# A change to a kernel

A Trainium2 kernel in raw Bass. Each change is traced through the code before it is run; then its result is given, and at the end why.

## The inputs

From the reference program:

~~~python
D_MODEL = 1024
BATCH = 1
SEQ = 1024
DEPTH = 1
N_MEM = 256
A_HEADS = 4
A_HEAD_DIM = 64
A_V_DIM = 2 * A_HEAD_DIM
B_GROUPS = ((128, 1), (512, 4), (2048, 16))
B_HEADS_PER_GROUP = 4
B_HEAD_DIM = 128
C_HEADS = 4
C_HEAD_DIM = 128
N_BRANCHES = 3
BRANCH_WIDTH = 512
D_FF = -(-8 * D_MODEL // (3 * 256)) * 256
Q_BLOCK = 128
EPS = 1e-6
ALIBI_MAX_BIAS = 8.0
A_QK_COLS = A_HEADS * 2 * A_HEAD_DIM
A_V_COLS = A_HEADS * A_V_DIM
B_COLS = len(B_GROUPS) * B_HEADS_PER_GROUP * B_HEAD_DIM
C_Q_COLS = C_HEADS * C_HEAD_DIM
IN_SIZES = (A_QK_COLS, A_QK_COLS, A_V_COLS, B_COLS, B_COLS, B_COLS, C_Q_COLS)
D_IN = sum(IN_SIZES)
DEPTH_2 = 2
MEM_LEN = 256
HEAD_DIM = 64
N_MIX_HEADS = D_MODEL // HEAD_DIM
N_MEM_HEADS = 4
N_TOK_HEADS = N_MIX_HEADS - N_MEM_HEADS
TOK_WIDTH = N_TOK_HEADS * HEAD_DIM
MEM_WIDTH = N_MEM_HEADS * HEAD_DIM
MIX_WIDTH = TOK_WIDTH + MEM_WIDTH
Q_LORA = 384
KV_LORA = 256
QK_NOPE = 64
QK_ROPE = 32
V_DIM = HEAD_DIM
QK_DIM = QK_NOPE + QK_ROPE
CONV_W = 4
def setup_inputs(seed=0):
    out = dict(first_inputs(seed))
    for name, value in second_inputs(seed + 1).items():
        if name != "x":
            out[name + "_2"] = value
    return out
def setup_inputs(seed=0):
    import zlib
    import numpy as np
    out = dict(_drawn_inputs(seed))
    spreads = {}
    factors = {'norm_mix': 3.367,
     'b_gate': 8.0,
     'a_q_norm': 5.952,
     'a_k_norm': 6.366,
     'a_lambda_k1': 8.0,
     'a_lambda_q2': 8.0,
     'a_subln': 6.578,
     'b_q_norm': 8.0,
     'b_k_norm': 8.0,
     'mem_norm': 8.0,
     'c_q_norm': 8.0,
     'c_k_norm': 8.0,
     'norm_ffn': 3.95,
     'mem_2': 3.108,
     'mla_q_norm_2': 8.0,
     'mla_w_uq_2': 2.713,
     'mla_kv_norm_2': 8.0,
     'lru_conv_b_2': 6.271,
     'lru_b_rgate_2': 64.0,
     'lru_b_igate_2': 64.0,
     'w_mem_kv_2': 2.995,
     'ln_g_2': 3.972,
     'ln_b_2': 3.506}
    for name, (base, spread) in spreads.items():
        noise = np.random.default_rng([zlib.crc32(name.encode()), seed]).standard_normal(out[name].shape)
        drawn = base * np.exp(spread * noise) if base else spread * noise
        out[name] = __import__('jax').numpy.asarray(drawn.astype(out[name].dtype))
    for name, factor in factors.items():
        out[name] = (out[name] * factor).astype(out[name].dtype)
    return out
~~~

## The kernel

This version passes the check below. Parts that the changes do not touch are left out, as marked.

~~~python
import math
from contextlib import ExitStack
import numpy as np
import concourse.bass as bass
from concourse import mybir
from concourse.alu_op_type import AluOpType as ALU
F = mybir.dt.float32
R = mybir.dt.float32r
I32 = mybir.dt.int32
ACT = mybir.ActivationFunctionType
AX = mybir.AxisListType
T = 1024
EPS = 1e-6
LAMBDA_INIT = 0.8 - 0.6 * math.exp(-0.3 * 0)
ALPHA = 4.0 ** 0.25
NEG = -1e30
A_TAB = 385
B_TAB = (256, 384, 384)
A_SLOPES = [2.0 ** (-2.0 * (h + 1)) for h in range(4)]
A_FILL = ((0, 8, 11), (8, 8, 12), (16, 8, 12), (24, 8, 8))
GATE_ORDER = (0, 2, 1)
# ... lines 22 to 28 stand in the diff
def weight_plan():
    plan, extra = [], {}
    def add(*parts):
        plan.append(list(parts))
    for c in range(4):
        add(("w_mem_kv", 0, 8, [(256 * c, 256)]))
    for c in range(2):
        add(("w_in", 0, 8, [(6144 + 256 * c, 256)]))
    for part in ("qk0", "v0", "qk1", "qk2", "v2", "qk3"):
        h = int(part[-1])
        if part[0] == "v":
            add(("w_in", 0, 8, [(1024 + 128 * h, 256)]))
        else:
            add(("w_in", 0, 8, [(128 * h, 128), (512 + 128 * h, 128)]))
    def heads_b(g, j):
        o = (g * 4 + j) * 128
        add(("w_in", 0, 8, [(1536 + o, 128), (3072 + o, 128)]))
    heads_b(0, 0)
    for j in range(4):
        heads_b(1, j)
        if j == 0:
            add(("w_in", 0, 8, [(4608, 256)]))
        heads_b(2, j)
        add(("w_in", 0, 8, [(4608 + (4 + j) * 128, 128), (4608 + (8 + j) * 128, 128)]))
        if j < 3:
            heads_b(0, j + 1)
        if j == 1:
            add(("w_in", 0, 8, [(4608 + 256, 256)]))
    for g in GATE_ORDER:
        for d in range(8):
            add(("w_gate", 0, 8, [(g * 1024 + d * 128, 128)]), ("w_branch", g * 512, 4, [(d * 128, 128)]))
    for c in range(4):
        if c % 2:
            extra[len(plan)] = c // 2
        add(("w_out", c % 2 * 512, 4, [(c // 2 * 512, 512)]))
    f0 = 0
    for nf in FFN_PARTS:
        for f in range(f0, f0 + nf):
            add(("w_ffn_gate", 0, 8, [(f * 128, 128)]), ("w_ffn_up", 0, 8, [(f * 128, 128)]))
# ... lines 68 to 82 left out
    for c in range(4):
        if c >= 2:
            extra[len(plan)] = c - 2
        add(("w_out_2", c % 2 * 512, 4, [(c // 2 * 512, 512)]))
# ... lines 87 to 90 left out
    for c in range(4):
        if c >= 2:
            extra[len(plan)] = c - 2
        add(("w_out_2", 1024 + c % 2 * 512, 4, [(c // 2 * 512, 512)]))
# ... lines 95 to 98 left out
def col_layout():
    at = 0
    for name, n in (("a_q_norm", 1), ("a_k_norm", 1), ("a_subln", 1), ("b_q_norm", 1), ("b_k_norm", 1),
                    ("c_q_norm", 1), ("c_k_norm", 1), ("b_gate", 24), ("lam", 256), ("q_norm", 384),
                    ("kv_norm", 256), ("conv_w", 24), ("conv_b", 6), ("b_r", 6), ("b_i", 6), ("lru_lam", 6),
# ... lines 104 to 113 left out
        self.full, self.read, self.before = (filled, use), (drained, use), (drained, use - 1)
# ... lines 115 to 140 left out
        self.e, self.seen, self.step, self.steps, self.last = e, {}, step, 0, (step, 0)
    def wait_ge(self, sem, value):
        if self.seen.get(sem.name, 0) < value:
            self.seen[sem.name] = value
            self.e.wait_ge(sem, value)
# ... lines 146 to 148 left out
    def sig(self, signal):
        self.last = signal
        return signal[0]
    def inner(self):
        self.steps += 1
        self.last = (self.step, self.steps)
        return self.step
def build(nc, d):
# ... lines 157 to 162 left out
    with ctx:
# ... lines 164 to 168 left out
        def signal(name, by=1):
            counted[name] = counted.get(name, 0) + by
            return (semaphore(name), counted[name])
        work = []
        def emit(kind, r=None):
            work.append((kind, r))
        BASE = 16512
        KB = 1024
# ... lines 177 to 207 left out
        def col(name, i=0, n=None):
            o, m = COLS[name]
            return cols[:, o + i:o + i + (m if n is None else n)]
        def load(name, dst, src, *after):
            r = Rec()
            r.dst, r.src, r.after, r.landed = dst, src, flat(*after), signal("ld_" + name, 16)
            emit("load", r)
            return r.landed
# ... lines 216 to 242 left out
        def w_split():
# ... lines 244 to 250 left out
            by_pool = i >= POOL_FROM and plan[i][0][0] in POOL_SPLITS or \
                (*plan[i][0][:2], plan[i][0][3][0][0]) in POOL_ROWS
# ... lines 253 to 342 left out
        t_ident = load("ident", ident[:, :], d["ident"])
# ... lines 344 to 354 left out
        def row_T(src, t, ready, dst=None, unmix=False):
# ... lines 356 to 361 left out
            for q0 in range(0, nk, 4):
                nb = min(4, nk - q0)
                r = Rec()
                r.src, r.nb, r.ready, r.place = src[:, q0 * 128:(q0 + nb) * 128], nb, flat(ready), TB.take()
                r.hi, r.lo = hi_t[:, q0:q0 + nb, cut], lo_t[:, q0:q0 + nb, cut]
# ... lines 367 to 377 left out
        t_m = [load(f"mem{t}", min_[t][:, :], d["mem"][t * 128:(t + 1) * 128, :]) for t in range(2)]
        t_gbm = load("gbm", gbm[:, :], d["mem_norm_b"])
        w_load()
        t_cols = load("cols", cols[:, :], d["cols"])
        t_x = {t: load(f"x{t}", xin[t][:, :], mixed_rows(d["x"], t)) for t in range(2)}
        t_gb1 = load("gb1", gb1[:, :], d["norm_mix_b"])
        w_load()
        t_x.update({t: load(f"x{t}", xin[t][:, :], mixed_rows(d["x"], t)) for t in range(2, 8)})
# ... lines 386 to 497 left out
        def evac(place, dsts, *free):
            r = Rec()
            r.place, r.dsts, r.free = place, dsts, flat(*free)
            emit("evac", r)
            return place.read
        class Att:
# ... lines 504 to 508 left out
            def scores(self, *us):
# ... lines 510 to 515 left out
                jobs = [(u, comp) for u in us for comp in u.comps]
# ... lines 517 to 520 left out
            def scored(self, jobs):
                mxs = [u.kept[0] if u.kept else stat(len(comp.pieces)) for u, comp in jobs]
                at_ = [comp.col for _, comp in jobs]
                for p in range(len(jobs[0][1].pieces)):
                    g = Rec()
                    g.parts = []
                    for x, (u, comp) in enumerate(jobs):
                        q, rhs, bias = comp.pieces[p]
                        r = Rec()
                        r.u, r.place, r.bias = u, self.sb.take(), bias
                        r.blocks = list(zip(q, rhs)) if isinstance(q, list) else [(q, rhs)]
# ... lines 532 to 539 left out
                for x, (u, comp) in enumerate(jobs):
                    mx, r = mxs[x], g.parts[x]
                    np_ = mx.shape[-1]
                    x_ = Rec()
                    x_.u, x_.e, x_.scored, x_.mx = u, u.E[:, comp.col:at_[x]], r.place.read, mx
                    if u.kept:
                        x_.den = u.kept[1]
                    elif not self.paired:
                        x_.den = stat(1)
                    elif u.mate:
                        x_.den = u.mate.den2[:, 1:2]
                    else:
                        u.den2 = stat(2)
                        x_.den = u.den2[:, 0:1]
                    x_.nm = mx if np_ == 1 else stat(1)
                    if np_ > 1:
                        x_.scored = signal("row_max")
                    x_.many = np_ > 1
                    x_.done = signal("exp")
                    emit("exp", x_)
                    u.dens.append(x_.den)
                    u.exps.append(x_.done)
# ... lines 562 to 578 left out
            def probs(self, u):
# ... lines 580 to 583 left out
                for q0 in range(0, nb, step):
                    r = Rec()
                    r.u, r.q0, r.k, r.place, r.ready = u, q0, min(step, nb - q0), TB.take(), u.e_ready
# ... lines 587 to 606 left out
            def steps(self, units, lag_t, fill=None, fill_n=0, lag_v=1):
                n = len(units)
                for i in range(n + lag_t + lag_v + 1):
                    qk_early()
                    unit = lambda k: units[k] if 0 <= k < n else None
                    last = unit(i - lag_t - lag_v)
# ... lines 613 to 616 left out
                    scored = [unit(i)]
                    if self.together and self.paired:
                        scored = [unit(i), unit(i + 1)] if i % 2 == 0 else [None]
                    turns = [stage(*us) for stage, us in ((self.scores, scored), (self.probs, [unit(i - lag_t)]), (self.combine, [unit(i - 1)])) if us[0]]
# ... lines 621 to 630 left out
                    valued = unit(i - lag_t - lag_v)
# ... lines 632 to 636 left out
                    last = unit(i - lag_t - lag_v - 1)
# ... lines 638 to 642 left out
        def unit(comps, ready, scale, nblk, ew, V, post, finish, btok=None, vready=(), v_at=None):
            u = Rec()
            u.comps, u.ready, u.scale, u.nblk, u.ew, u.V = comps, ready, scale, nblk, ew, V
            u.post, u.finish, u.btok, u.vready, u.v_at = post, finish, flat(btok), list(vready), v_at
            u.ocol, u.mate, u.begin, u.after, u.later, u.oT_free, u.og = 0, None, None, None, None, [], None
            u.kept, u.scored, u.cuts = None, None, [(128 * k, 128) for k in range(nblk)]
            return u
        def comp(col_, pieces):
            c = Rec()
            c.col, c.pieces = col_, pieces
            return c
# ... lines 654 to 683 left out
        for c in range(2):
            ch = Chunk()
            def ev(t, p, c=c):
                qk_evac(t, p, 128, [(ckT[:, 2 * c + s, t * 128:(t + 1) * 128], col("c_k_norm"), None) for s in range(2)],
# ... lines 688 to 700 left out
        def projC(c):
            ch = Chunk()
            def ev(t, p):
                qk_evac(t, p, 128, [(cqT[:, 2 * c + s, t * 128:(t + 1) * 128], col("c_q_norm"), None) for s in range(2)],
# ... lines 705 to 712 left out
        t_tabA = load("tabA", atab[:, 0:4 * A_TAB], d["tabA"], mT[0].full, mT[1].full)
        t_outC = []
        units = []
        for h in range(4):
            for qt in range(8):
                u = unit([comp(0, [(cqT[:, h, qt * 128:(qt + 1) * 128], ckT[:, h, :], None)])],
                         lambda h=h: [fin_ck[3], fin_cq[7 if h < 2 else 15]], 128 ** -0.5, 2, 128,
                         [cV[:, k, h * 128:(h + 1) * 128] for k in range(2)], post_plain, fin_T, vready=[fin_cv[-1]])
                u.oT = coT[:, h, qt * 128:(qt + 1) * 128]
# ... lines 722 to 748 left out
        def projA(h):
            ch = Chunk()
            def ev(t, p):
                cut = slice(t * 128, (t + 1) * 128)
                qk_evac(t, p, 64, [(aq[h % 2][:, cut], aq_gain[:, h:h + 1], lambda: a_scored(h - 2)),
                                   (ak[h % 2][:, cut], col("a_k_norm"), None)],
# ... lines 755 to 774 left out
        def projB(g, j):
            ch = Chunk()
            def ev(t, p):
# ... lines 778 to 781 left out
                qk_evac(t, p, 128, [(dst[0], col("b_q_norm"), lambda: heads_free(g, j)), (dst[1], col("b_k_norm"), lambda: heads_free(g, j))],
# ... lines 783 to 848 left out
        def key_order(qt):
            r, i = qt // 2, qt % 2
            return [(r + m) % 4 for m in range(4)], [A_TAB * m + 129 - 128 * i - (r + m >= 4) for m in range(4)]
        for h in range(4):
            for qt in range(8):
                q, k, tb = aq[h % 2], ak[h % 2], atab
                res, at_ = key_order(qt)
                cut = slice(qt * 128, (qt + 1) * 128)
                comps = []
                for c in range(2):
                    half = slice(64 * c, 64 * c + 64)
                    pieces = []
                    for p in (0, 2):
                        step = at_[p + 1] - at_[p]
                        bias = tb[:, at_[p]:at_[p] + 2 * step].rearrange("p (g c) -> p g c", g=2)[:, :, 0:256]
                        pieces.append(([q[half, cut]] * 2, [k[half, 256 * x:256 * x + 256] for x in res[p:p + 2]], bias))
                    comps.append(comp(T * c, pieces))
                u = unit(comps, lambda h=h: [a_fin[h], t_tabA], A_SLOPES[h], 8, 128,
                         [aV[h % 3][:, 2 * x + y, :] for x in res for y in range(2)], post_norm, fin_T,
                         v_at=lambda h=h: a_vfin[h // 2])
                u.oT, u.og, u.oT_free = aoT[:, qt * 128:(qt + 1) * 128], subln8, oA_free[qt // 4]
                a_units.append(u)
                if qt % 4 == 3:
                    u.after = lambda fin, h=h, hf=qt // 4: store_half(h, hf, fin)
# ... lines 873 to 894 left out
        def gates():
            for g in GATE_ORDER:
                first = g == GATE_ORDER[0]
                def split_out():
                    for c in range(4):
                        r = Rec()
                        r.src, r.hi, r.lo = orw[:, c, :], ohi[:, c, :], olo[:, c, :]
                        r.free = flat(gm["load"][c // 2], b_read, gm["branch"])
# ... lines 903 to 905 left out
                    if g != GATE_ORDER[-1]:
                        nxt = GATE_ORDER[GATE_ORDER.index(g) + 1]
                        gm["load"] = [load(f"out{nxt}", orw[:, c:c + 2, :], d["outs"][nxt][:, c:c + 2, :],
# ... lines 909 to 957 left out
        def near_stats(j):
            near_kept[j] = store("stat", d["stat"][j].rearrange("a (t p) -> p a t", p=128), n_stat[:, :, :],
                                 b_units[16 * j + 7].exps, scattered=True)
            far_at[j] = load("stat", n_far[:, :, :].rearrange("p a (i r) -> p a i r", i=2),
                             d["stat"][j].rearrange("a (i p r) -> p a i r", i=2, r=4), near_kept[j], b_wts.get((j - 1, 1)))
        def b_weights(j, i):
# ... lines 964 to 972 left out
            w_at[j, i] = load("bw", bW[:, :].rearrange("p (a s) -> p a s", a=2), d["bw"][j, i:i + 1].broadcast_to((128, 2, 512)), w_kept[-1],
# ... lines 974 to 989 left out
        def near_unit(j, t):
# ... lines 991 to 993 left out
            V = [v0[0:64, 1024:1152] if t == 0 else v0[:, 128 * t - 64:128 * t + 64],
                 v0[0:64, 1152:1280] if t == 7 else v0[:, 128 * t + 64:128 * t + 192]]
            u = unit([comp(0, [(bq[0][:, 128 * t:128 * t + 128], bk[0][:, k0:k1], btab[j % 2][:, o:o + k1 - k0])])],
# ... lines 997 to 1004 left out
        def far_unit(j, i, r):
# ... lines 1006 to 1008 left out
            u = unit([comp(0, [([bq[1][:, qc], bq[2][:, qc]], [bk[1][:, kc], bk[2][:, kc]], far)])],
# ... lines 1010 to 1022 left out
        def load_table(j):
            t_tab = load(f"tabB{j % 2}", btab[j % 2][:, :], d["tabB"][j], b_units[16 * j - 17].exps if j > 1 else a_done)
# ... lines 1025 to 1035 left out
        def b_fills():
# ... lines 1037 to 1056 left out
            gm["load"] = [load("out0", orw[:, 0:2, :], d["outs"][0][:, 0:2, :], t_outA, b_units[55].s_full)]
            for n in range(12):
                if n == 8:
                    gm["load"].append(load("out0", orw[:, 2:4, :], d["outs"][0][:, 2:4, :], t_outA, b_units[63].s_full))
# ... lines 1061 to 1074 left out
        t_x1 = {t: load(f"xb{t}", x1[:, t, :], mixed_rows(d["x"], t), osp, gm["branch"]) for t in range(8)}
# ... lines 1076 to 1082 left out
        def row_tiles(chunks, lhs, blocks, add, finish, by_block=False, eager=True):
            w_eager[0] = eager
            def some(t, p, cs_, todo, n):
                nk = 8 // len(cs_)
                for x, ch in enumerate(cs_):
# ... lines 1088 to 1136 left out
        t_gbf = load("gbf", gbf[:, :], d["norm_ffn_b"], mix_read)
# ... lines 1138 to 1173 left out
        for nf in FFN_PARTS:
# ... lines 1175 to 1202 left out
            if f0 < 22:
# ... lines 1204 to 1213 left out
                if f0 == 18:
                    m2r = rest("m2r", [8, 256], F, 32 * KB)
                    t_m2 = load("mem2", m2r[:, :, :], d["mem2T"], m)
# ... lines 1217 to 1256 left out
        cs = rest("cs", [8, 16], F, 84 * KB)
        sn = rest("sn", [8, 16], F, 84 * KB + 512)
# ... lines 1259 to 1263 left out
        t_pos = load("pos", pos[:, :], d["pos"], scr_free)
# ... lines 1265 to 1268 left out
        def z_row(t):
            rr = []
            for o, n, name in ((0, 384, "q_norm"), (384, 256, "kv_norm")):
# ... lines 1272 to 1274 left out
                r.out, r.gain, r.free = r.src, col(name), []
# ... lines 1276 to 1304 left out
        emit("kr")
# ... lines 1306 to 1312 left out
        def gate_half(ch, s, w0, hf, parts, *free):
# ... lines 1314 to 1316 left out
            for a, b in zip(parts, parts[1:]):
# ... lines 1318 to 1341 left out
        def inh(name, shape, dtype, off):
            assert off + 4 * int(np.prod(shape)) <= 64 * KB
            return at(name, shape, dtype, H + off)
        mq = inh("mq", [8, 192], F, 0)
        mqT = [[inh(f"mqT{z_}{s}", [T], F, (6 + 8 * z_ + 4 * s) * KB) for s in range(2)] for z_ in range(2)]
        mkT = [[inh(f"mkT{z_}{s}", [T], F, (22 + 8 * z_ + 4 * s) * KB) for s in range(2)] for z_ in range(2)]
        mV = [inh(f"mV{i}", [8, 128], F, (38 + 4 * i) * KB) for i in range(2)] + [rest("mV2", [8, 128], F, 72 * KB)]
        mE = [inh(f"mE{i}", [T], F, (46 + 4 * i) * KB) for i in range(2)] + [rest("mE2", [T], F, 76 * KB)]
# ... lines 1350 to 1352 left out
        nE = [inh(f"nE{i}", [256], F, (46 + i) * KB) for i in range(4)]
        nPT = [inh(f"nPT{i}", [256], F, (54 + i) * KB) for i in range(4)]
        mPT = [inh(f"mPT{i}", [T], F, (54 + 4 * i) * KB) for i in range(2)] + [rest("mPT2", [T], F, 80 * KB)]
        mO = [inh(f"mO{i}", [128], F, 62 * KB + 512 * i) for i in range(2)]
        def post_pair(self, u):
            u.g_ready = flat(g_tok[u.strip])
            emit("pair_mul", u)
            u.fin = u.v_place.read
        def pair_units(qt, strip, make):
            us = []
            for s in range(2):
                u = make(s)
                u.strip = strip
                u.gate = gT[:, strip, qt * 128:(qt + 1) * 128]
                if s:
                    u.mate = us[0]
                us.append(u)
            return us
        def mem_units(kvl, *ready):
            us = []
            for p in range(2):
                for qt in range(8):
                    us += pair_units(qt, 6 + p, lambda s: unit(
                        [comp(0, [(qm[64 * s:64 * s + 64, p, qt * 128:(qt + 1) * 128], kvl[64 * s:64 * s + 64, 0, p, :], None)])],
                        lambda: list(ready), 64 ** -0.5, 2, 64,
                        [kvl[:, 1, k, (2 * p + s) * 64:(2 * p + s) * 64 + 64] for k in range(2)], post_pair, None,
                        vready=ready))
            return us
        mem_us = mem_units(kv[0], kv_tok[0], qm_tok)
        attG = Att([x[:, :] for x in gE], [x[:, :] for x in gPT], [x[:, :] for x in gO], SB2, OB2, together=True, paired=True)
        for s_ in (attG.E, attG.PT, attG.O):
            s_.free = [[z_last, kr_done] for _ in s_.bufs]
        attG.run(mem_us[:24], lag_t=2, lag_v=2, fill=first_gates(), fill_n=1)
        u = mem_us[23]
        for m in gate_strips(2, (0, 8), u.fin, u.v_full, u.exps[-1], u.s_full):
            pass
        h_free = [m]
        attN = Att([x[:, :] for x in nE], [x[:, :] for x in nPT], [x[:, :] for x in mO], SB2, OB2, together=True, paired=True)
        for s_ in (attN.E, attN.PT, attN.O):
            s_.free = [list(h_free) for _ in s_.bufs]
        pairs, n_done = [], []
        def kr_turns():
# ... lines 1395 to 1401 stand in the diff
            return flat(h_free, pairs[p - 2][-1].s_full if p >= 2 else None)
        def set_v(p):
# ... lines 1404 to 1411 stand in the diff
            qpair = (chi[:, 0:3, :], clo[:, 0:3, :])
            cpair = (chi[:, 3:5, :], clo[:, 3:5, :])
            for t0 in range(0, 8, 2):
                b = DB.take()
                for t in (t0, t0 + 1):
                    mm3(b, b.ps[:, (t - t0) * 192:(t - t0) * 192 + 192], views(qpair, sl(t * 128, 128)),
                        views(ch.part(0), slice(0, 192)), 3, ch.split, c_ready[0], last=t > t0)
# ... lines 1419 to 1427 stand in the diff
                evac(b, [(mkT[z_][s][0:64, cut], b.ps[64 * s:64 * s + 64, :]) for s in range(2)], set_q(p))
                yield
            for s in range(2):
                for t0 in (0, 4):
                    q = Rec()
                    q.place, q.rotated, q.free = DB.take(), r.done, set_q(p)
                    q.src = [mq[:, t0 + j, s * 96:s * 96 + 96] for j in range(4)]
                    q.dst = mqT[z_][s][0:96, t0 * 128:t0 * 128 + 512]
                    emit("mq_turn", q)
                    yield
            q_turned[0] = [q.place.full]
            p_fin[p] = q.place.read
            for t0 in range(0, 8 if p % 2 == 0 else 0, 2):
                b = DB.take()
                for t in (t0, t0 + 1):
                    m = mm3(b, b.ps[:, (t - t0) * 256:(t - t0 + 1) * 256], views(cpair, sl(t * 128, 128)),
                            views(ch.part(2), slice(0, 256)), 2, ch.split, last=t > t0)
                bv = b.ps[:, :].rearrange("p (t c) -> p t c", t=2)
                p_vfin[p] = p_vfin[p + 1] = evac(
                    b, [(mV[(p + x_) % 3][:, t0:t0 + 2, :], bv[:, :, 128 * x_:128 * x_ + 128]) for x_ in range(2)], set_v(p))
                yield
            ch.done(m)
        proj0, kr_places = proj(0), []
        def first_proj():
            for n in range(4):
                yield next(proj0)
            for place in kr_turns():
                kr_places.append(place)
# ... lines 1456 to 1466 stand in the diff
            s_.free = [[h_free, n_done] for _ in s_.bufs]
        for p in range(6):
            us = []
            for qt in (7, 6, 5, 4, 3, 2, 1, 0):
                def make(s, p=p, qt=qt):
                    z_ = p % 2
                    pieces = []
                    for k0 in range(0, qt + 1, 4):
                        n = min(4, qt + 1 - k0)
# ... lines 1476 to 1482 stand in the diff
            pairs.append(us)
        def fills_m():
            for p in range(1, 6):
                for n in range(1 if p % 2 == 0 else 3):
                    yield
                yield from proj(p)
                for n in range(1 if p % 2 == 0 else 3):
                    yield
        us = [u for pair in pairs for u in pair]
        y_rows = {}
        def y_split(hf, ks, free_of):
            for k in ks:
                y_rows[k, hf] = split_half(gT, 0.5 / ALPHA, k, hf, free_of(k))
        m_steps = attM.steps(us, lag_t=2, fill=fills_m(), fill_n=1, lag_v=2)
        for i, _ in enumerate(m_steps):
            if i - len(us) in (0, 1, 2):
                y_split(0, [i - len(us)], lambda k: [pairs[k][-1].fin, us[-1].s_full, pairs[4][-1].v_full, q_turned[0]])
        c_dead = us[-1].v_full
        m_fin = us[-1].fin
        w_eager[0] = False
        DB = DB_ALL
        lng = rest("lng", [T], F, 64 * KB)
        lnb = rest("lnb", [T], F, 68 * KB)
        lsq = rest("lsq", [T], F, 16 * KB)
        lcen = rest("lcen", [T], F, 20 * KB)
        def out_ln(layer, res, t_res, made, free, after):
            order = (0, 1, 2, 3, 4, 6, 7, 5)
            t_g = load(f"lng{layer}", lng[:, :], d["ln_g_b"][layer], free)
            t_b = load(f"lnb{layer}", lnb[:, :], d["ln_b_b"][layer], free)
            chunks = four_chunks()
            chunks[0]()
            read = lambda *ks: [y_rows[k, hf] for k in ks for hf in range(2)]
            open_extra(f"ln{layer}", 0, 72 * KB, 80 * KB, free)
            y_split(1, (0, 1, 2, 3), made)
            open_extra(f"ln{layer}", 1, 0, 8 * KB, read(0, 1, 2, 3))
            y_split(1, (6, 7, 4, 5), made)
            sums = {}
            def add(t, j, p):
# ... lines 1521 to 1541 left out
        t_rx2 = {t: load(f"x2b{t}", x1b[:, t, :], d["x2"][t * 128:(t + 1) * 128, :], x2_free(), c_dead) for t in range(8)}
        h_free = [us[-1].v_full, us[-1].fin]
# ... lines 1544 to 1549 left out
        made_of = lambda k: [mem_us[-1].fin if k > 5 else pairs[k][-1].fin, h_free]
# ... lines 1551 to 1555 left out
        for hf in range(2):
# ... lines 1557 to 1576 left out
        t_lw = load("lruw", lw[:, :, :, :], d["lruw"], free1, ln_tok[7])
        t_kv1b = load("kv1b", kv[0][:, :, :, :], d["kv1"], t_kv1, o2_last)
# ... lines 1579 to 1583 left out
        attL = Att([x[:, :] for x in lE] + [col("q_norm", 0, 256)], [x[:, :] for x in lPT] + [col("lam"), col("q_norm", 256, 256)],
# ... lines 1585 to 1605 left out
        y_made = lambda k: [mem_us[-1].fin if k > 5 else g_tok[k], h_free]
# ... lines 1607 to 1609 left out
        for s in range(6):
# ... lines 1611 to 1634 left out
            if s == 5:
                h_free = [m]
# ... lines 1637 to 1662 left out
        t_rh1 = {t: load(f"h1b{t}", x1b[:, t, :], d["h1"][:, t, :], h1_st[7], l_dead) for t in range(8)}
# ... lines 1664 to 1672 left out
        def _(e):
            w = Waits(e, None)
            for kind, r in work:
# ... lines 1676 to 1678 left out
                elif kind == "load":
# ... lines 1680 to 1687 left out
        def _(e):
# ... lines 1689 to 1704 left out
            for kind, r in work:
# ... lines 1706 to 1739 left out
                elif kind == "prob":
                    w.wait_ge(*r.place.before)
                    w.wait_each(r.ready)
                    for j, (o, n) in enumerate(r.u.cuts[r.q0:r.q0 + r.k]):
# ... lines 1744 to 1774 left out
                elif kind == "kr_turn":
                    w.wait_ge(*r.place.before)
                    w.wait_ge(*r.rotated)
                    turn(r.place, [kr96[:, r.q0 + j, :] for j in range(4)], 96).then_inc(r.place.full[0], 1)
# ... lines 1779 to 1788 left out
        def _(e):
            w = Waits(e, semaphore("act_step"))
            for kind, r in work:
# ... lines 1792 to 1823 left out
                elif kind == "evac":
                    w.wait_ge(*r.place.full)
                    w.wait_each(r.free)
                    for x, (dst, src) in enumerate(r.dsts):
                        w.wait_ge(*w.last)
                        a = e.activation(dst, src, ACT.Copy)
                        a.then_inc(w.sig(r.place.read) if x == len(r.dsts) - 1 else w.inner(), 1)
# ... lines 1831 to 1840 left out
                elif kind == "prob" and not r.by_dve:
# ... lines 1842 to 1844 left out
                    dst = r.u.PT[:, r.q0 * 128:(r.q0 + r.k) * 128]
# ... lines 1846 to 1872 left out
                    w.wait_ge(*r.diff)
                    e.activation(r.w[1], r.w[1], ACT.Exp).then_inc(w.sig(r.ratio), 1)
                elif kind == "gate_tanh":
                    w.wait_ge(*w.last)
                    w.wait_ge(*r.gate.full)
                    w.wait_each(r.t_free)
                    e.activation(r.t[:, :], r.gate.ps[:, :], ACT.Tanh, scale=0.5, bias=r.bias).then_inc(w.sig(r.gate.read), 1)
                elif kind == "rows_split":
                    w.wait_ge(*w.last)
                    w.wait_each(r.free)
                    e.activation(r.hi, r.src, ACT.Copy, scale=r.scale).then_inc(w.sig(r.hi_done), 1)
                elif kind == "silu":
                    w.wait_ge(*w.last)
                    w.wait_ge(*r.gate.full)
                    w.wait_each(r.t_free)
                    e.activation(r.t[:, :], r.gate.ps[:, :], ACT.Tanh, scale=0.5).then_inc(w.sig(r.tanh), 1)
                    w.wait_ge(*w.last)
                    w.wait_ge(*r.up.read)
                    w.wait_each(r.f_free)
                    e.activation(r.hi, r.t[:, :], ACT.Copy, scale=0.5).then_inc(w.sig(r.hi_done), 1)
                elif kind == "m2_split":
                    w.wait_ge(*w.last)
                    w.wait_ge(*t_m2)
                    e.activation(m2h[:, :, :], m2r[:, :, :], ACT.Copy).then_inc(w.sig(m2_hi), 1)
                elif kind == "rope":
                    w.wait_ge(*w.last)
                    w.wait_ge(*ang_done)
                    w.wait_each(rope_free)
                    e.activation(sn[:, :, :], rt[2][:, :, :], ACT.Sin).then_inc(w.inner(), 1)
                    w.wait_ge(*w.last)
                    e.activation(cs[:, :, :], rt[3][:, :, :], ACT.Sin).then_inc(w.sig(t_rope), 1)
                elif kind == "gate_strip":
                    w.wait_ge(*w.last)
                    w.wait_ge(*r.place.full)
                    w.wait_each(r.free)
                    e.activation(r.o, r.place.ps[:, :], ACT.Tanh, scale=0.5).then_inc(w.sig(r.tanh), 1)
                elif kind == "kr_turn":
                    w.wait_ge(*r.place.full)
                    w.wait_each(r.free)
# ... lines 1912 to 1918 stand in the diff
                    w.wait_each(r.free)
                    e.activation(r.dst, r.place.ps[0:96, :], ACT.Copy).then_inc(w.sig(r.place.read), 1)
                elif kind == "ln_stats":
                    w.wait_ge(*w.last)
                    w.wait_ge(*r.mean)
                    w.wait_each(r.free)
                    e.activation(lsq[:, :], r.r, ACT.Square, bias=r.sum0, accum_out=r.ss).then_inc(w.sig(r.summed), 1)
                elif kind == "lru_small":
                    w.wait_ge(*w.last)
                    w.wait_ge(*lz_ab)
                    e.activation(ex, ab, ACT.Exp, scale=-1.0).then_inc(w.sig(lz_ex), 1)
                elif kind == "lru_gate":
                    w.wait_ge(*w.last)
                    w.wait_ge(*r.place.full)
                    w.wait_each(r.free)
                    w.wait_ge(*t_lm)
                    e.activation(r.dst, r.place.ps[:, :], ACT.Tanh, scale=0.5, bias=r.bias).then_inc(w.sig(r.place.read), 1)
                elif kind == "decay_exp":
                    s = slice(r.s, r.s + 1)
                    w.wait_ge(*w.last)
                    w.wait_ge(*t_lm)
                    e.activation(av[:, :], rg[:, :], ACT.Exp, scale=ab[:, s], bias=ab[:, s]).then_inc(w.sig(r.a_done), 1)
                    w.wait_ge(*w.last)
                    e.activation(tv[:, :], rg[:, :], ACT.Tanh, scale=lm[:, s], bias=lm[:, s]).then_inc(w.sig(r.t_done), 1)
                elif kind == "decay_root":
                    w.wait_ge(*w.last)
                    e.activation(tv[:, :], tv[:, :], ACT.Sqrt, scale=0.25).then_inc(w.sig(r.root), 1)
        @block.vector
        def _(e):
            w = Waits(e, semaphore("dve_step"))
            def inner(make):
                w.wait_ge(*w.last)
                make().then_inc(w.inner(), 1)
            def lo_of(r, src):
                e.tensor_tensor(r.lo, src, r.hi.bitcast(F), ALU.subtract).then_inc(w.sig(r.lo_done), 1)
            def rotate(x1_, x2_, o1, o2, w1_, w2_, done):
                for out, a, b in ((w1_[0], x1_, cs), (w1_[1], x2_, sn), (w2_[0], x1_, sn), (w2_[1], x2_, cs)):
                    w.wait_ge(*w.last)
                    e.tensor_tensor(out, a, b[:, :, :], ALU.mult).then_inc(w.inner(), 1)
                w.wait_ge(*w.last)
                e.tensor_tensor(o1, w1_[0], w1_[1], ALU.subtract).then_inc(w.inner(), 1)
                w.wait_ge(*w.last)
                e.tensor_tensor(o2, w2_[0], w2_[1], ALU.add).then_inc(w.sig(done) if done else w.inner(), 1)
            def angles():
# ... lines 1963 to 1965 left out
                pb = posf[:, :].rearrange("p (t o) -> p t o", o=1).broadcast_to((128, 8, 16))
                fb = col("inv_freq").rearrange("p (o c) -> p o c", o=1).broadcast_to((128, 8, 16))
# ... lines 1968 to 1972 left out
                for out, shift in ((rt[2][:, :, :], 0.0), (rt[3][:, :, :], 0.25)):
                    inner(lambda: e.tensor_scalar(k, a, 1.0 / (2.0 * math.pi), shift, ALU.mult, ALU.add))
                    inner(lambda: e.tensor_scalar(k, k, MAGIC, None, ALU.add))
                    inner(lambda: e.tensor_scalar(k, k, MAGIC, None, ALU.subtract))
                    for c_, src in zip(TWO_PI_PARTS, (a, out, out)):
                        inner(lambda: e.scalar_tensor_tensor(out, k, -c_, src, ALU.mult, ALU.add))
                    if shift:
                        inner(lambda: e.tensor_scalar(out, out, 0.5 * math.pi, None, ALU.add))
# ... lines 1981 to 1983 left out
            def lru_consts():
                w.wait_each(lru_free)
                inner(lambda: e.tensor_scalar(lm, col("lru_lam"), -1.0, None, ALU.mult))
                w.wait_ge(*w.last)
                e.tensor_tensor(ab, lm, col("lru_lam"), ALU.max).then_inc(w.sig(lz_ab), 1)
# ... lines 1989 to 2001 left out
                inner(lambda: e.tensor_scalar(ex, col("b_r"), 0.5, None, ALU.mult))
                inner(lambda: e.tensor_scalar(zq, col("b_i"), 0.5, None, ALU.mult))
# ... lines 2004 to 2009 left out
            for kind, r in work:
# ... lines 2011 to 2019 left out
                elif kind == "row_T":
# ... lines 2021 to 2023 left out
                    e.tensor_tensor(r.lo, pv, r.hi.bitcast(F), ALU.subtract).then_inc(w.sig(r.place.read), 1)
                elif kind == "small":
                    lv = [col("lam", 64 * i, 64) for i in range(4)]
# ... lines 2027 to 2033 left out
                    inner(lambda: e.tensor_tensor(nlam, lsum[:, 3:4], lsum[:, 2:3], ALU.subtract))
                    inner(lambda: e.tensor_scalar(nlam, nlam, -LAMBDA_INIT, None, ALU.add))
                    for h, slope in enumerate(A_SLOPES):
                        inner(lambda: e.tensor_scalar(aq_gain[:, h:h + 1], col("a_q_norm"), 0.125 / slope, None, ALU.mult))
                    inner(lambda: e.tensor_scalar(subln8, col("a_subln"), 1.0 - LAMBDA_INIT, None, ALU.mult))
                    w.wait_ge(*w.last)
                    e.tensor_scalar(hb_gate, col("b_gate"), 0.5, None, ALU.mult).then_inc(w.sig(t_small), 1)
# ... lines 2041 to 2049 left out
                elif kind == "qk_scale":
                    n3 = r.nb.rearrange("p (s c) -> p s c", c=r.dh)
                    bc = r.ss.rearrange("p (s o) -> p s o", o=1).broadcast_to((128, r.nseg, r.dh))
# ... lines 2053 to 2074 left out
                elif kind == "r_spread":
# ... lines 2076 to 2080 left out
                    both = r.mate.den2.rearrange("p (s o) -> p s o", o=1).broadcast_to((128, 2, 64))
# ... lines 2082 to 2094 left out
                elif kind == "prob" and r.by_dve:
# ... lines 2096 to 2098 left out
                    dst = r.u.PT[:, r.q0 * 128:(r.q0 + r.k) * 128]
# ... lines 2100 to 2112 left out
                elif kind == "b_weights":
                    (nm, ns), (fm, fs), (wn, wf) = r.near, r.far, r.w
                    w.wait_each(r.ready)
                    inner(lambda: e.tensor_tensor(wf, nm, fm, ALU.subtract))
# ... lines 2117 to 2139 left out
                    w.wait_each(r.mix_free)
                    out = r.mix if r.first else t
                    e.scalar_tensor_tensor(out, t, 1.0, b, ALU.add, ALU.mult).then_inc(w.sig(r.branch.read), 1)
                    if not r.first:
                        w.wait_ge(*w.last)
                        e.tensor_tensor(r.mix, r.mix, t, ALU.add).then_inc(w.sig(r.mixed), 1)
                elif kind == "rows_split":
                    w.wait_ge(*w.last)
                    w.wait_ge(*r.hi_done)
                    x = e.scalar_tensor_tensor(r.lo, r.src, r.scale, r.hi.bitcast(F), ALU.mult, ALU.subtract)
                    x.then_inc(w.sig(r.lo_done), 1)
                elif kind == "row_add":
                    w.wait_ge(*w.last)
                    w.wait_ge(*r.place.full)
                    w.wait_each(r.before)
                    e.tensor_tensor(r.o, r.place.ps[:, :], r.o, ALU.add).then_inc(w.sig(r.place.read), 1)
                elif kind == "silu":
                    t, g, b = r.t[:, :], r.gate, r.up
                    w.wait_ge(*w.last)
                    w.wait_ge(*r.tanh)
                    e.scalar_tensor_tensor(t, t, 1.0, g.ps[:, :], ALU.add, ALU.mult).then_inc(w.sig(g.read), 1)
                    w.wait_ge(*w.last)
                    w.wait_ge(*b.full)
                    e.tensor_tensor(t, t, b.ps[:, :], ALU.mult).then_inc(w.sig(b.read), 1)
                    w.wait_ge(*w.last)
                    w.wait_ge(*r.hi_done)
                    x = e.scalar_tensor_tensor(r.lo, t, 0.5, r.hi.bitcast(F), ALU.mult, ALU.subtract)
                    x.then_inc(w.sig(r.lo_done), 1)
                elif kind == "m2_split":
                    w.wait_ge(*w.last)
                    w.wait_ge(*m2_hi)
                    e.tensor_tensor(m2l[:, :, :], m2r[:, :, :], m2h[:, :, :].bitcast(F), ALU.subtract).then_inc(w.sig(m2_lo), 1)
                elif kind == "rope":
                    angles()
                elif kind == "kr":
                    w.wait_ge(*z_all)
                    w.wait_ge(*t_rope)
                    w.wait_ge(*kr_set)
                    t = [x[:, :, :] for x in rt]
# ... lines 2179 to 2187 stand in the diff
                    e.scalar_tensor_tensor(r.o, r.o, 1.0, r.place.ps[:, :], ALU.add, ALU.mult).then_inc(w.sig(r.place.read), 1)
                elif kind == "pair_mul":
                    w.wait_ge(*w.last)
                    w.wait_ge(*r.v_place.full)
                    w.wait_each(r.g_ready)
                    inner(lambda: e.tensor_tensor(r.gate, r.v_place.ps[:, 128:256], r.gate, ALU.mult))
                    w.wait_ge(*w.last)
                    e.tensor_tensor(r.gate, r.v_place.ps[:, 0:128], r.gate, ALU.mult).then_inc(w.sig(r.v_place.read), 1)
                elif kind == "ln_add":
                    w.wait_ge(*w.last)
                    w.wait_ge(*r.place.full)
                    w.wait_ge(*r.before)
                    x = e.tensor_tensor_reduce(out=r.o, in0=r.place.ps[:, :], in1=r.o, scale=ALPHA, scalar=0.0,
                                               op0=ALU.add, op1=ALU.add, accum_out=r.sum)
                    x.then_inc(w.sig(r.place.read), 1)
                elif kind == "ln_stats":
                    w.wait_ge(*w.last)
                    x = e.tensor_scalar(r.sum0, r.sum0, r.sum1, -1.0 / T, ALU.add, ALU.mult)
                    x.then_inc(w.sig(r.mean), 1)
                    w.wait_each(r.loaded)
                    w.wait_each(r.free)
                    inner(lambda: e.scalar_tensor_tensor(lcen[:, :], r.r, r.sum0, r.g, ALU.add, ALU.mult))
                elif kind == "ln_apply":
                    w.wait_ge(*r.rstd)
                    w.wait_ge(*w.last)
                    e.scalar_tensor_tensor(r.r, lcen[:, :], r.ss, r.b, ALU.mult, ALU.add).then_inc(w.sig(r.done), 1)
                elif kind == "lru_small":
                    lru_consts()
                elif kind == "lru_pad":
                    pad_up()
                elif kind == "conv":
                    s, o = r.s, xc[:, r.cut]
                    w.wait_ge(*w.last)
                    w.wait_ge(*r.up_ready)
                    e.tensor_scalar(o, up[:, r.at:r.at + 512], col("conv_w", 4 * s, 1), col("conv_b", s, 1),
                                    ALU.mult, ALU.add).then_inc(w.inner(), 1)
                    for k in range(1, 4):
                        w.wait_ge(*w.last)
                        x = e.scalar_tensor_tensor(o, up[:, r.at + k:r.at + k + 512], col("conv_w", 4 * s + k, 1), o, ALU.mult, ALU.add)
# ... lines 2227 to 2241 left out
        def _(e):
            w = Waits(e, semaphore("pool_step"))
            for kind, r in work:
                if kind == "half_neg":
                    e.memset(half_neg, -0.5).then_inc(w.sig(t_hn), 1)
                elif kind == "w_split" and r.by_pool:
# ... lines 2248 to 2252 left out
                    e.tensor_tensor(r.lo, r.raw, r.hi.bitcast(F), ALU.subtract).then_inc(w.sig(r.lo_done), 1)
# ... lines 2254 to 2261 left out
                elif kind == "kr":
# ... lines 2263 to 2265 left out
def tables():
# ... lines 2267 to 2271 left out
    for j in range(4):
        row = []
        for g in range(3):
# ... lines 2275 to 2282 left out
            row.append(np.where(ok, -sb[g, j] * np.abs(dd) * math.sqrt(128.0), NEG))
        tab_b.append(np.concatenate(row, axis=1))
# ... lines 2285 to 2287 left out
def kernel(**inputs):
# ... lines 2289 to 2291 left out
    mats = {
# ... lines 2293 to 2296 left out
        "w_out_2": a["w_out_2"].reshape(2048, 1024), "lru_w_in_2": a["lru_w_in_2"][0],
# ... lines 2298 to 2304 left out
        stream.append(np.concatenate(row, axis=1).reshape(-1))
    rows = lambda v: np.broadcast_to(v.reshape(1, -1), (128, v.size))
    feat = lambda v: v.reshape(-1, 128).T
    vec = {
# ... lines 2309 to 2312 left out
        "lam": rows(np.concatenate([a["a_lambda_q1"], a["a_lambda_k1"], a["a_lambda_q2"], a["a_lambda_k2"]], axis=1)),
        "q_norm": rows(a["mla_q_norm_2"]), "kv_norm": rows(a["mla_kv_norm_2"]),
# ... lines 2315 to 2325 left out
    arrays = {
# ... lines 2327 to 2330 left out
        "ln_g_b": np.broadcast_to(a["ln_g_2"][:, None, :], (2, 128, 1024)),
        "ln_b_b": np.broadcast_to(a["ln_b_2"][:, None, :], (2, 128, 1024)),
# ... lines 2333 to 2344 left out
~~~

## The check

Each version is built for the chip and then run in the instruction-level simulator with its race detector on. The run must end, and the outputs must be finite and agree with the reference within bounds. A version can fail by a data race, a semaphore race, a deadlock, NaN or inf, wrong values, a read of memory that it has not written, or a refusal by the build. The simulator fills memory that was never written with NaN and refuses most reads of bytes that still belong to an earlier tile. The race detector takes semaphore waits and drains, with what follows from them, as order. Queue order serves between TensorE's matmuls and transposes, except in the row-tile case below; on another engine it does not order a compute instruction's write after an earlier compute instruction's read, whatever the distance. It also counts as data races, when nothing orders them, two engines on one PSUM bank and 32-partition quadrant, reads included; two matmuls from different row tiles of one tiling mode into one bank and quadrant; and two Pool instructions in which different Q7 cores both read or both write the same 16 partitions, the cores being counted from each operand's start partition. A wait on an engine's compute instruction covers its earlier compute instructions. Most reads of SBUF or PSUM bytes last written under another tensor's name are refused, padding included.

## Change 1, to the kernel above

~~~diff
--- before.py
+++ after.py
@@ -22,7 +22,7 @@
 SPLIT_PARTS = 2
 POOL_PARTS = 4
 POOL_FROM = 5
-POOL_ROWS = (("w_out_2", 1024, 0), ("w_out_2", 1536, 0), ("w_out_2", 1024, 512))
+POOL_ROWS = (("w_out_2", 0, 0), ("w_out_2", 512, 0), ("w_out_2", 1024, 0), ("w_out_2", 1536, 0), ("w_out_2", 1024, 512))
 POOL_SPLITS = ("w_in", "mla_w_uq_2", "lru_w_in_2")
 FFN_PARTS = (2, 4, 4, 4, 4, 4)
 TWO_PI_PARTS = (6.28125, 0.0019340515136718750, 1.2556351e-06)
@@ -1395,7 +1395,7 @@
             for q0 in (0, 4):
                 r = Rec()
                 r.q0, r.place, r.free, r.rotated = q0, TB.take(), flat(h_free), kr_done
-                r.dsts = [mkT[z_][s][64:96, q0 * 128:q0 * 128 + 512] for z_ in range(2) for s in range(2)]
+                r.dsts = [mkT[0][s][64:96, q0 * 128:q0 * 128 + 512] for s in range(2)]
                 emit("kr_turn", r)
                 yield r.place
         def set_q(p):
@@ -1404,8 +1404,9 @@
             return flat(h_free, pairs[p - 2][-1].v_full if p >= 2 else n_done)
         q_turned = [h_free]
         p_fin, p_vfin = {}, {}
-        rt2 = [col("lam", 128 * i, 128).rearrange("p (t c) -> p t c", c=16) for i in range(2)] + \
-              [inh(f"rt2_{i}", [8, 16], F, 63 * KB + 512 * i)[:, :, :] for i in (0, 1)]
+        rt2 = [x.rearrange("p (t s c) -> p t s c", s=2, c=16) for x in
+               (col("lam"), col("q_norm", 0, 256), col("kv_norm"), inh("rt2", [256], F, 63 * KB)[:, :])]
+        per_head = lambda x: x[:, :, :].rearrange("p t (o c) -> p t o c", o=1).broadcast_to((128, 8, 2, 16))
         def proj(p):
             z_ = p % 2
             ch = Chunk()
@@ -1419,9 +1420,12 @@
                 q_read = evac(b, [(mq[:, t0:t0 + 2, :], b.ps[:, 0:384].rearrange("p (t c) -> p t c", t=2))], q_turned[0])
                 yield
             r = Rec()
-            r.read, r.done = q_read, signal("q_rotated")
+            r.read = q_read
             emit("q_rotate", r)
             for hf in range(2):
+                if hf:
+                    r.done = signal("q_rotated")
+                    emit("q_rotated", r)
                 cut = slice(hf * 512, hf * 512 + 512)
                 b = DB.take()
                 m = mm3(b, b.ps[:, :], views(ch.part(1), slice(0, 128)), views(cpair, cut), 2, ch.split)
@@ -1456,11 +1460,12 @@
                 yield
                 yield next(proj0)
             kr_places.append(load("tabM", tabM[:, :], d["tabM"], place.full))
+            kr_places.append([load(f"kr{s}", mkT[1][s][64:96, :], mkT[0][s][64:96, :], place.read, h_free) for s in range(2)])
             yield from proj0
         fill = first_proj()
         attN.run(mem_us[24:], lag_t=2, lag_v=2, fill=fill, fill_n=lambda i: 4 if i == 0 else 1)
         drain(fill)
-        kr_tok, t_tabM = kr_places[1].read, kr_places[2]
+        kr_tok, t_tabM = [kr_places[1].read, kr_places[3]], kr_places[2]
         n_done[:] = [mem_us[-1].v_full, mem_us[-1].fin, mem_us[-1].s_full]
         attM = Att([x[:, :] for x in mE], [x[:, :] for x in mPT], [x[:, :] for x in mO], SB2, OB2, paired=True)
         for s_ in (attM.E, attM.PT, attM.O):
@@ -1476,7 +1481,7 @@
                         last = k0 + n == qt + 1
                         pieces.append((mqT[z_][s][0:96, qt * 128:(qt + 1) * 128], mkT[z_][s][0:96, k0 * 128:(k0 + n) * 128],
                                        tabM[:, 512 - n * 128:512] if last else None))
-                    return unit([comp(0, pieces)], lambda: [p_fin[p], kr_tok], 1.0 / math.sqrt(96.0), qt + 1, 64,
+                    return unit([comp(0, pieces)], lambda: [p_fin[p], kr_tok[p % 2]], 1.0 / math.sqrt(96.0), qt + 1, 64,
                                 [mV[p % 3][:, k, 64 * s:64 * s + 64] for k in range(qt + 1)], post_pair, None,
                                 btok=t_tabM, v_at=lambda: p_vfin[p])
                 us += pair_units(qt, p, make)
@@ -1912,7 +1917,7 @@
                     for x, dst in enumerate(r.dsts):
                         w.wait_ge(*w.last)
                         a = e.activation(dst, r.place.ps[64:96, :], ACT.Copy)
-                        a.then_inc(w.sig(r.place.read) if x == 3 else w.inner(), 1)
+                        a.then_inc(w.sig(r.place.read) if x == 1 else w.inner(), 1)
                 elif kind == "mq_turn":
                     w.wait_ge(*w.last)
                     w.wait_ge(*r.place.full)
@@ -2179,9 +2184,16 @@
                     rotate(z[:, :, 640:656], z[:, :, 656:672], kr96[:, :, 64:80], kr96[:, :, 80:96], t[0:2], t[2:4], kr_done)
                 elif kind == "q_rotate":
                     w.wait_ge(*r.read)
-                    for s in range(2):
-                        a, b = mq[:, :, s * 96 + 64:s * 96 + 80], mq[:, :, s * 96 + 80:s * 96 + 96]
-                        rotate(a, b, a, b, rt2[0:2], rt2[2:4], r.done if s else None)
+                    a, b = [mq[:, :, :].rearrange("p t (s c) -> p t s c", s=2)[:, :, :, o:o + 16] for o in (64, 80)]
+                    for out, x_, cs_ in zip(rt2, (a, b, a, b), (cs, sn, sn, cs)):
+                        w.wait_ge(*w.last)
+                        e.tensor_tensor(out, x_, per_head(cs_), ALU.mult).then_inc(w.inner(), 1)
+                elif kind == "q_rotated":
+                    a, b = [mq[:, :, :].rearrange("p t (s c) -> p t s c", s=2)[:, :, :, o:o + 16] for o in (64, 80)]
+                    w.wait_ge(*w.last)
+                    e.tensor_tensor(a, rt2[0], rt2[1], ALU.subtract).then_inc(w.inner(), 1)
+                    w.wait_ge(*w.last)
+                    e.tensor_tensor(b, rt2[2], rt2[3], ALU.add).then_inc(w.sig(r.done), 1)
                 elif kind == "gate_strip":
                     w.wait_ge(*w.last)
                     w.wait_ge(*r.tanh)
~~~

### Trace

1. The diff, hunk by hunk.
 - `POOL_ROWS` gains ("w_out_2", 0, 0) and ("w_out_2", 512, 0). Those two chunks' hi/lo split moves to Pool.
 - `kr_turns` writes only `mkT[0][s][64:96]`, two destinations per turn.
 - `rt2` becomes four 256-column scratch views: `lam`, `q_norm` 0 to 256, `kv_norm`, and a tensor "rt2" at H+63 KB. `per_head` broadcasts cs/sn over two heads.
 - In `proj`, `q_rotate` is split. The signal "q_rotated" and a second record are emitted before the hf=1 matmul.
 - `first_proj` adds two SBUF-to-SBUF loads, "kr0" and "kr1".
 - `kr_tok` becomes a two-entry list, indexed by `p % 2`.
 - The ACT final index goes from 3 to 1.
 - DVE computes both heads in one instruction per product, then combines them in a new branch.

2. `POOL_ROWS`. The key is `(*plan[i][0][:2], plan[i][0][3][0][0])`. For the first `w_out_2` group, c=0 gives ("w_out_2", 0, 0), c=1 gives (.., 512, 0), and c=2,3 have column 512 and stay off Pool. Does this meet an untried shape? Each chunk is 4 row blocks by 512 columns, the same as the ("w_out_2", 1024, 0) chunk already there. Pool's `e.tensor_tensor(r.lo, r.raw, r.hi.bitcast(F), ...)` works on SBUF, with no PSUM operand. The consumers follow `ch.split` and `lo_done`, which the chosen engine signals. The slot waits are in left-out lines. Chunks c=0,1 carry no `extra`, since that begins at c>=2. No fault shows.

3. `kr_turn` on ACT. `r.dsts` has two entries, so x runs 0, 1. At x=0 the increment goes to `w.inner()`; at x=1 it goes to `w.sig(r.place.read)`. With `x == 1` the place is released exactly once, by the last read of the bank. A leftover `x == 3` would have hung; the diff changes it.

4. The DMA copies. After the loop in `first_proj`, `place` is the second turn's (q0=4). Its `place.read` is incremented by ACT's fourth copy, and a wait on it covers ACT's earlier instructions, so columns 0 to 511 from the q0=0 turn are covered too. Source rows 64:96 by 1024 columns are fully written under `mkT0{s}`. The destination lies in H at 30 to 38 KB. Its earlier users are covered by `h_free`, which the old ACT writes also waited for and the loads still list.

5. Is the copy a cast? `mkT` is allocated with `F` on both sides, so both dtypes are float32. The Trainium skill's DMA page ties casts, and any float32r destination, to SWDGE; this copy has neither. Each side's partitions come from dim 0, 32 of them, in 4 KiB rows. This operand is legal.

6. Could the loads block their queue for ever? They wait on the second `kr_turn`. PE's part needs `kr_done` and an earlier TB use, ACT's part needs `place.full` and `h_free`, and all of that is emitted earlier. `tabM` already waits on `place.full` of the same place. Nothing emitted before the load depends on something loaded after it.

7. Does an odd pair wait for its copy? `kr_places` is [place0, place1, tabM, [kr0, kr1]]. Index 3 is the list and index 2 is still `tabM`. Even p takes `kr_places[1].read`; odd p takes both loads. `ready` for odd p is then [p_fin, [kr0, kr1]], a nested list. `flat` accepts nesting elsewhere: `flat(h_free, ...)`, and `s_.free = [[h_free, n_done] ...]`. Whether `scores` or `wait_each` flattens `ready()` is in left-out lines, so this stays a residual risk and not a finding.

8. Write-after-read on the copy. In proj(2) and proj(4), `evac` rewrites only `mkT[0][s][0:64]`, while the DMA reads partitions 64:96. Later reuse of H waits on `us[-1]`, which comes after the odd pairs' scores and so after both DMA completions. The semaphores "ld_kr0" and "ld_kr1" each serve one DMA of 16, so no increments mix.

9. Scratch space. "rt2" is 256*4 = 1024 bytes at 63 KB, ending at 65536 = 64 KB. The assert in `inh` uses `<=`, so it holds. `mO` occupies 62 to 63 KB, so there is no overlap. `col("lam")`, `col("kv_norm")` and `col("q_norm", 0, 256)` are each 256 wide = 8*2*16. The string "rt2" might equal the name of one of the older `rt` tensors. Their creation and the body of `at` are left out, so no refusal can be claimed.

10. Are the gains dead before being overwritten? `z_row` reads `col(name)` for q_norm and kv_norm. The DVE kr branch, earlier in the queue, waits `z_all`. The first `q_rotate` also waits `r.read`, the evac of matmuls over all eight token tiles that waited `c_ready[0]`. `kv_norm` feeds c blocks 3 to 4, and `c_ready[0]` covers those rows too. The next printed user is `attL`, whose scratch comes long after `us[-1]`, hence after rotation p=5. These bytes remain in tensor `cols`, written by DVE before DVE reads them, so no cross-name read appears.

11. The arithmetic. `mq` viewed as p t (s c) has steps 192, 96, 1 with c = 96. Slices 64:80 and 80:96 give shape 128, 8, 2, 16. The zip gives rt2[0]=a*cos, rt2[1]=b*sin, rt2[2]=a*sin, rt2[3]=b*cos. Then a = rt2[0]-rt2[1] and b = rt2[2]+rt2[3], which is what `rotate` computed. The operands have three free dims; the Trainium skill's scalar-operand page gives this layout three 3-D patterns. Does 3-D there count free dims? The ISA operand carries partitions separately in `num_active_channels`, so it does. The `per_head` steps are 16, 0, 1, a broadcast read. All inputs start at partition 0.

12. Ordering across the split. Other DVE work can fall between the two records. Each product waits `w.last`, the new branch waits `w.last` before the subtract and again before the add, and `w.last` covers every earlier DVE instruction. All products finish reading a and b before the subtract writes a. In the next pair, the rt2 products wait on `w.last`, past the previous add.

13. Is `r.done` set in time? At hf=0 only the mkT evac runs. At hf=1 the signal is counted and the record emitted; afterwards `q.rotated = r.done` is read by four `mq_turn` records. `r` stays local to the generator. Six pairs give values 1 to 6, in emission order, all incremented by DVE. The next pair's `evac` into mq waits `q_turned[0]`, PE's last transpose, and that followed the rotation.

14. Weighing. No certain fault is found. The riskiest new access is the read of `mkT[1][s][64:96]`, closed by `lambda: [p_fin[p], kr_tok[p % 2]]` together with the loads' wait on `place.read`. The unseen points are flattening of `ready` and the name "rt2". The forecast is that the version passes.

Verdict before the run: it passes the check (chance of passing: 77 in 100).

### Result

The version passed the check. It also gave the right result on a Trainium2 chip.

## Why change 1 passed

A near version failed with a semaphore race:

~~~text
SemaphoreRace: PE (I-17004) waits for semaphore $211 s_ld_kr >= 16, which can be met by SP (I-659) (incremented it to 16) and also by SP (I-660) (incremented it to 32): on hardware the wait may pass after either.
~~~

From that version to this one:

~~~diff
--- before.py
+++ after.py
@@ -1461,5 +1461,5 @@
                 yield next(proj0)
             kr_places.append(load("tabM", tabM[:, :], d["tabM"], place.full))
-            kr_places.append([load("kr", mkT[1][s][64:96, :], mkT[0][s][64:96, :], place.read, h_free) for s in range(2)])
+            kr_places.append([load(f"kr{s}", mkT[1][s][64:96, :], mkT[0][s][64:96, :], place.read, h_free) for s in range(2)])
             yield from proj0
         fill = first_proj()
~~~

The riskiest new access is an odd pair's read of `mkT[1][s][64:96]`, which a DMA now writes instead of ACT. Two copies are in flight together, since both wait only on `place.read` and `h_free`. The passing line is `load(f"kr{s}", ...)`. `load` takes its completion from `signal("ld_" + name, 16)`, so each copy gets its own semaphore and its own target of 16.

In the near version both copies used the name `"kr"`, so `counted` gave them targets 16 and 32 on one semaphore. The message names exactly that: PE (I-17004) waits `s_ld_kr >= 16`, which SP (I-659) or SP (I-660) can meet. PE's waiter is likely a scores matmul of the first odd pair, reached through `kr_tok[p % 2]`.

The rule stands in both the message and the Trainium skill's DMA page. A DMA's 16 increments come from engines that finish independently, so with two in flight on one semaphore, 16 does not prove that the first has landed. The wait that the message names therefore proves neither copy landed; the list for odd pairs also holds the target 32, which only both copies together reach, so an actual stale read is not shown. The near version's effect on a chip is not run; this version was right there.

The waits on the source side hold too. ACT makes four copies, two per turn, and the second turn's `place.read` covers all of them.

The trace in hindsight. The forecast was right. Step 8 decided it: "ld_kr0" and "ld_kr1" each serve one DMA of 16, which is the exact point where the near version broke. Step 4 (four ACT copies covered by the second turn's `place.read`) and step 7 (odd pairs take both loads) complete the protection. Steps 2, 7 and 9 leaned on left-out lines: the split's slot waits, the flattening of `ready()`, and the body of `at`. Step 11 inferred that "3-D" counts free dimensions. The result settles the open doubts of 7 and 9: the nested list is accepted and the name "rt2" is not refused. It also shows that the three-free-dimension operands build.

To carry over. When one copy becomes several DMAs issued together, check how the semaphore is chosen: if it is keyed by a name, DMAs in flight under one name can fill each other's count, so a wait for part of the total, with nothing else to order them, does not prove which has landed; a name for each, with the consumer waiting for every one of them, is one cure.
